# A change to a kernel

A Trainium2 kernel in raw Bass. Each change is traced through the code before it is run; then its result is given, and at the end why.

## The inputs

From the reference program:

~~~python
D_MODEL = 1024
BATCH = 1
SEQ = 256
DEPTH = 2
HEAD_DIM = 64
NA_HEADS = 8
GQA_Q_HEADS = 8
GQA_KV_HEADS = 2
GRID_W = 64
NA_WIN_ROWS = 8
NA_WIN_COLS = 16
SWA_WINDOW = 128
SWA_BLOCK = 128
ROPE_THETA = 10000.0
PEER_HEADS = 8
PEER_N_KEYS = 128
PEER_N_EXPERTS = PEER_N_KEYS * PEER_N_KEYS
PEER_TOPK = 16
PEER_KEY_DIM = 256
PEER_CHUNK = 128
N_BRANCH = 2
EPS = 1e-6
NA_WIDTH = NA_HEADS * HEAD_DIM
GQA_Q_WIDTH = GQA_Q_HEADS * HEAD_DIM
GQA_KV_WIDTH = GQA_KV_HEADS * HEAD_DIM
IN_SPLITS = (NA_WIDTH, 2 * NA_WIDTH, 3 * NA_WIDTH,
             3 * NA_WIDTH + GQA_Q_WIDTH,
             3 * NA_WIDTH + GQA_Q_WIDTH + GQA_KV_WIDTH,
             3 * NA_WIDTH + GQA_Q_WIDTH + 2 * GQA_KV_WIDTH)
IN_COLS = IN_SPLITS[-1] + N_BRANCH * D_MODEL
CTX_LEN = 256
D_MIX = D_MODEL
W_ATTN = D_MIX // 4
W_FOURIER = D_MIX // 4
W_CONV = D_MIX // 4
W_POOL = D_MIX // 4
N_Q_HEADS = W_ATTN // HEAD_DIM
N_KV_HEADS = 2
Q_PER_KV = N_Q_HEADS // N_KV_HEADS
N_FOURIER_HEADS = 4
def setup_inputs(seed=0):
    out = dict(first_inputs(seed))
    for name, value in second_inputs(seed + 1).items():
        if name != "x":
            out[name + "_2"] = value
    return out
def setup_inputs(seed=0):
    import zlib
    import numpy as np
    out = dict(_drawn_inputs(seed))
    spreads = {}
    factors = {'norm_mix': 6.101,
     'gate_bias': 8.0,
     'qk_norm': 7.759,
     'na_rpb': 3.153,
     'swa_sink': 8.0,
     'norm_ffn': 5.435,
     'g_norm1_2': 5.109,
     'g_norm2_2': 10.591,
     'q_norm_g_2': 8.0,
     'k_norm_g_2': 8.0,
     'conv_dw_b_2': 55.588,
     'conv_ln_g_2': 64.0,
     'conv_ln_b_2': 64.0,
     'pool_scale_2': 7.326}
    for name, (base, spread) in spreads.items():
        noise = np.random.default_rng([zlib.crc32(name.encode()), seed]).standard_normal(out[name].shape)
        drawn = base * np.exp(spread * noise) if base else spread * noise
        out[name] = __import__('jax').numpy.asarray(drawn.astype(out[name].dtype))
    for name, factor in factors.items():
        out[name] = (out[name] * factor).astype(out[name].dtype)
    return out
~~~

## The kernel

This version passes the check below. Parts that the changes do not touch are left out, as marked.

~~~python
import math
from contextlib import ExitStack
import numpy as np
import concourse.bass as bass
from concourse import mybir
FP32 = mybir.dt.float32
U32 = mybir.dt.uint32
ALU = mybir.AluOpType
ACT = mybir.ActivationFunctionType
AX = mybir.AxisListType
P = 128
D = 1024
KD = D // P
T = 256
TT = T // P
DEPTH = 2
EPS = 1e-6
HD = 64
NA_HEADS = 8
GQA_HEADS = 8
GRID_W = 64
GRID_H = T // GRID_W
WIN_ROWS, WIN_COLS = 8, 16
SWA_WINDOW = 128
THETA = 10000.0
KEYS = 128
TOPK = 16
PEER_HEADS = 8
HALVES = 2 * PEER_HEADS
CONV = 31
CONV_PAD = CONV // 2
POOL_WINDOWS = (2, 4, 8, 16)
D_FF = 2816
KF = D_FF // P
N_MOD = 6 * KD
# ... lines 36 to 42 stand in the diff
TM_WIDE = WIDE
MOD_PAD = P // WIDE
MOD_ROUNDS = N_MOD // (WIDE * WIDE)
MOD_STEPS = MOD_ROUNDS * KD
MOD_FIRST, MOD_NORM = (0, 3), (3, 3)
MOD_UNITS = [[u for u in range(N_GATE) if l == 0 or u not in (4, 8, 12)] for l in range(DEPTH)]
MOD_TURN, MOD_MERGE, MOD_QUERY = 1, 1, 3
MOD_AHEAD = 2
GQA_ORDER = [h for pair in zip(range(4), range(4, 8)) for h in pair]
ATT2_ORDER = [0, 2, 1, 3]
def columns(parts):
    at, out = 0, {}
    for name, n in parts:
        out[name] = (at, n)
        at += n
    return out, at
C1, C1_N = columns([
    ("ones_d", P), ("head_mean", P), ("rot1", P), ("ident", P), ("iota16", TOPK), ("eps", 1), ("cond", 2 * KD)]
    + [(f"{n}{l}", w) for l in range(DEPTH) for n, w in (
        ("b_mod", N_MOD), ("g_mix", KD), ("g_ffn", KD), ("g_qk", 4), ("gate_bias", N_GATE), ("sink", GQA_HEADS),
        ("sub_keys", 2 * KEYS))]
    + [("cos1", 2 * T), ("sin1", 2 * T), ("swa_mask", 2 * T), ("na_mask", 2 * T)])
C1_FIXED = C1["cos1"][0]
C2, C2_N = columns([(f"{n}{l}", w) for l in range(DEPTH) for n, w in (
    ("g1", KD), ("g2", KD), ("g_q", 1), ("g_k", 1), ("dw_w", 2 * CONV), ("dw_b", 2),
    ("ln_g", 2), ("ln_b", 2), ("pool_scale", 2))] + [
    ("ones_c", P), ("dft_d", 2 * P), ("dft_n", 2 * TT * T), ("pool", len(POOL_WINDOWS) * TT * T),
    ("rot2", P), ("cos2", 2 * T), ("sin2", 2 * T)])
C2_VECTORS = C2["ones_c"][0]
C2_CONTEXT = C2["rot2"][0]
TILES_MIX1 = N_MOD * KD + (N_QK1 + N_V1 + N_GATE) * KD + 2 * KD * 4 + KD * KD + HALVES * KD
TILES_MIX2 = (N_FM2 + TM_WIDE) * KD + 4 + 2 + 4 + KD * KD
TILES_FFN2 = 2 * KF * KD + KD * KF
TILES_CONTEXT = (TILES_MIX2, TILES_FFN2 + 2 * KD)
TILES_L2 = (N_FM2 + TM_WIDE) * KD + 4 + 4 + 2 + KD * KD + 2 * KF * KD + KD * KF
def blocks(tiles):
    return -(-tiles // BT)
ENDS = [sum(blocks(TILES_MIX1 + TILES_CONTEXT[m]) for m in range(l + 1)) for l in range(DEPTH)]
N_BLOCKS = -(-sum(blocks(TILES_MIX1 + TILES_CONTEXT[l]) + blocks(TILES_L2) for l in range(DEPTH)) // RING) * RING
# ... lines 82 to 88 stand in the diff
Y_AT = 4
UP_AT = 8
SIDE_AT = 2
DIAGS = 8
CONTEXT_AT = (8, 4)
FFN_AT, FFO_AT = 18, 84
def beside(l, n):
    q, last = divmod(n, GROUP)
    beat = q - CONTEXT_AT[1]
    if l == 0 or last != GROUP - 1 or q % TILE_GROUPS < 2 * Y_AT:
        return False
    return FFO_AT <= beat < FFO_AT + 2 * KD or FFN_AT <= beat < FFO_AT and q % 2 == 1
def last_beside(l, t):
    return max(n for n in range(t * SLOTS, (t + 1) * SLOTS) if beside(l, n))
ON_PE = [[n for n in range(PICKS) if not beside(l, n)] for l in range(DEPTH)]
PLACE = [{n: p for p, n in enumerate(ON_PE[l])} for l in range(DEPTH)]
CONTEXT_FM = (5, 6, 7, 8, 0, 1, 2, 3, 4)
CONTEXT_UNITS = 8
TOKEN_FM = (5, 6, 7, 8, 0, 1, 2, 3, 4)
NORMS_AFTER = 8
TAPS_FIRST = 22
TAPS_BEFORE = {4: 3, 5: 4, 6: 4, 7: 4, 8: 3}
TAPS_THEN = 10
TAPS_LAST = 3
MIX_BEFORE = ("dft", "dft", "pool")
OUT_BESIDE = 4
OUT_BEFORE_PW, OUT_AFTER_PW = {("G1", 2): (2, 3), ("G0", 3): (6,), ("G1", 3): (7,)}, ((0, 1), (4, 5))
MIX_BETWEEN = {("G0", 0): ("dft",), ("G1", 0): ("pool",), ("G0", 1): ("mean",), ("G1", 1): ("four", "four"), ("G0", 2): ("var",),
               ("G1", 2): ("plin", "plin")}
PAIRS_AHEAD = 2
PROBS = 2 * (PAIRS_AHEAD + 1)
def context_items(l):
    beats = {}
    def put(beat, name, n=1):
        beats.setdefault(beat, []).extend([name] * n)
    if l == 0:
        put(2, "cnorm")
        for i in range(N_FM2):
            put(14 + 2 * i, "cfm")
        for j in range(3):
            put(27 + 2 * j, "chn")
        for t in range(TT):
            put(34 + 3 * t, "ctm")
        for u in range(CONTEXT_UNITS):
            put(38 + 3 * u, "cS")
            put(47 + 3 * u, "cT")
            put(51 + 3 * u, "cO")
        for beat, name in ((61, "cmean"), (64, "cdft"), (67, "cdft"), (70, "cpool"), (73, "cdft"), (74, "cpool"),
                           (77, "cfour"), (78, "cfour"), (79, "cplin"), (80, "cplin"), (81, "cvar"),
                           (89, "cpw"), (90, "cpw")):
            put(beat, name)
        for n in range(KD):
            put(94 + 2 * n, "cout")
    else:
        put(2, "cfnorm")
        for j in range(KF):
            put(FFN_AT + 3 * j, "cffn")
            put(FFN_AT + 3 * j + 1, "cffn")
        for n in range(KD):
            put(FFO_AT + 2 * n, "cffo")
        for beat, name in ((107, "cknorm"), (116, "ckey"), (117, "cval"), (120, "ckn")):
            put(beat, name)
    return beats
HEADS_FIRST = 4
LATE_PIECE = 3
def late_query(h):
    return (2 * KD * (h - HEADS_FIRST + 1) - 1) // LATE_PIECE
LATE_COPY = {late_query(h) + 1: h for h in range(HEADS_FIRST, PEER_HEADS)}
LATE_SCORE = {late_query(h) + 2: h for h in range(HEADS_FIRST, PEER_HEADS)}
LATE_END = max(LATE_SCORE)
# ... lines 159 to 165 stand in the diff
        nonlocal at
        table.setdefault(name, []).extend(range(at, at + n))
        at += n
    def attention(name, units, beside=None, layer=None):
        for kind, p in attention_order(units // 2)[PAIRS_AHEAD if beside else 0:]:
            if layer is not None:
                for between in MIX_BETWEEN.get((kind, p), ()):
                    add(f"{between}{layer}")
            if kind in "TO" or kind == "S" and beside:
                add(name + kind, 2)
            elif beside:
                add(beside)
    for l in range(DEPTH):
        for name, n in (("norm", 1), ("qk", 2), ("headnorm", 1), ("qk", 1), ("headnorm", 1), ("qk", 1), ("headnorm", 1),
                        ("qk", 1), ("headnorm", 1), ("qk", 1), ("headnorm", 1), ("attS", 2), ("qk", 1), ("headnorm", 2),
                        ("val", TT), ("attS", 2), ("rot", 2), ("val", 1), ("rot", 1)):
            add("att%dS" % l if name == "attS" else f"{name}{l}", n)
        attention(f"att{l}", N_GATE, f"gate{l}")
        add(f"branch{l}", 8)
        for name, n in (("out", 4), ("fnorm", 1)):
            add(f"{name}{l}", n)
        for name in QUERY_ORDER:
            add(f"{name}{l}")
        context = context_items(l)
        for q in range(GROUPS):
            if q in LATE_SCORE:
                add(f"score{l}")
            if q + 1 in LATE_COPY:
                add(f"query{l}")
            if q == ROWS_AT:
                add(f"rows{l}", 2)
            if q == TILE_GROUPS + UP_AT // GROUP:
                add(f"ytr{l}", 2)
            for name in context.get(q - CONTEXT_AT[l], ()):
                add(name)
        add(f"ytr{l}", 2)
    for l in range(DEPTH):
        for name, n in (("fm", 1), ("norm2_", 1), ("fm", NORMS_AFTER - 1), ("hn2_", 3), ("fm", N_FM2 - NORMS_AFTER),
                        ("tm", TT), ("rot2_", 2)):
            add(f"{name}{l}", n)
        for name in MIX_BEFORE:
            add(f"{name}{l}")
        attention(f"attx{l}", 8, layer=l)
        for name, n in (("pw", 2), ("out2_", KD - OUT_BESIDE), ("ffn", 1), ("fnorm2_", 1),
                        ("ffn", 2 * KF - 1), ("ffo", 8)):
            add(f"{name}{l}", n)
    return table
def attention_order(pairs):
    steps = [("S", p) for p in range(PAIRS_AHEAD)]
    for p in range(pairs):
        steps.append(("G0", p))
        steps.append(("T", p))
        if p + PAIRS_AHEAD < pairs:
            steps.append(("S", p + PAIRS_AHEAD))
        steps.append(("G1", p))
        steps.append(("O", p))
    return steps
ITEMS = item_table()
def program(nc, stream, consts1, consts2, x_in, ctx_in, na_bias, experts, out):
    ctx = ExitStack()
    with ctx:
        def sb(name, shape, dt=FP32):
            return ctx.enter_context(nc.sbuf_tensor(name, shape, dt))
        ring = sb("ring", [P, RING, BT, P])
        x1 = sb("x1", [P, KD, T])
        h1 = sb("h1", [P, KD, T])
        c1 = sb("c1", [P, C1_FIXED])
        lent = sb("lent", [P, C1_N - C1_FIXED])
        xc = sb("xc", [P, KD, T])
        key_c = sb("key_c", [P, DEPTH, T])
        val_c = sb("val_c", [P, DEPTH, TT, P])
        small = sb("small", [P, 4 * 512])
        mx = sb("mx", [P, PROBS, 2])
        neg_mx = sb("neg_mx", [P, PROBS, 2])
        total = sb("total", [P, PROBS, 2])
        sink_e = sb("sink_e", [P, PROBS, 2])
        arena = sb("arena", [P, ARENA])
        work = [ctx.enter_context(nc.psum_tensor(f"work{b}", [P, 512], FP32)) for b in range(4)]
        sc_t = sb("sc_t", [P, KD, MOD_PAD])
        mod_row = sb("mod_row", [P, 2, 512])
        mods = sb("mods", [P, DEPTH, N_MOD, 2])
        acc = ctx.enter_context(nc.psum_tensor("acc", [P, 2 * D], FP32))
        y_acc = [acc[:, t * D:(t + 1) * D] for t in range(TT)]
        tok = [acc[:, D:2 * D].rearrange("p (k t) -> p k t", t=P), h1[:, :, 0:P]]
        used = [0]
        def carve(*shape):
            n = math.prod(shape)
            view = arena[:, used[0]:used[0] + n]
            used[0] += n
            assert used[0] <= ARENA, used[0]
# ... lines 256 to 263 left out
        after_norms = used[0]
        used[0] = 0
        merged = carve(KD, T)
        mtmp = carve(2, 2 * T)
        used[0] = 14 * T
        gates = carve(N_GATE, T)
        o1 = carve(8, T)
        assert used[0] <= after_norms
        used[0] = after_norms
# ... lines 273 to 279 left out
        used[0] = 0
        rows = carve(ROWS, 2 * D)
        down, up = rows[:, :, 0:D], rows[:, :, D:2 * D]
        lent_at = used[0]
# ... lines 284 to 286 left out
        sv = carve(2, TOPK)
        si_f = carve(2, TOPK)
        si = carve(2, TOPK).bitcast(U32)
        cand = carve(TOPK, TOPK)
        cand_rest = carve(TOPK * TOPK)
        top = carve(TOPK)
        sel = carve(TOPK).bitcast(U32)
        place_i = carve(2, TOPK).bitcast(U32)
        place_f = carve(2 * TOPK)
        eq = carve(2 * TOPK, TOPK)
        key = carve(2 * TOPK)
        expert_f = carve(TOPK)
        expert = carve(PICKS).bitcast(U32)
        expd = carve(PICKS)
        ssum = carve(HEADS)
        gate = carve(PICKS)
        dot = carve(PICKS)
        gel = carve(PICKS)
        diag = carve(DIAGS, P)
        y_row = carve(D)
        rnorm_f = carve(T)
        y_side = y_row
        spare_at = used[0]
        gx_at = spare_at - T - D - DIAGS * P
        gx = arena[:, gx_at:gx_at + KD * T].rearrange("p (k t) -> p k t", t=T)
        sq_part = eq[:, :, :].rearrange("p a b -> p (a b)")
        def lend(view, at, *shape):
            view = view[:, at:at + math.prod(shape)]
            return view.rearrange("p (a b) -> p a b", b=shape[1]) if len(shape) == 2 else view
        mod_flat = mod_row[:, :, :].rearrange("p a b -> p (a b)")
        c2_c = arena[:, lent_at:lent_at + C2_CONTEXT]
        c2_v = arena[:, spare_at:spare_at + C2_VECTORS]
        h_c = lend(lent, 0, KD, T)
        mix_c = h_c
        raw_c = lend(small, 0, 3, T)
        ca_c = lend(small, 4 * T, 2, T)
        f_c = ca_c
        cv_c = lend(small, 6 * T, 2, T)
        ab_c = lend(small, 0, TT, 2 * T)
        csq_c = lend(small, 0, 2, T)
        cs_c = lend(small, 2 * T, 2, T)
        p_c = lend(mod_flat, 0, TT, 2 * P)
        sq_c = lend(mod_flat, 0, 3, T)
        yf_c = lend(mod_flat, 2 * T, 2, T)
        prob_t_c = [lend(arena, lent_at + C2_CONTEXT, T)]
        assert C2_CONTEXT + T <= HALVES * T
        used[0] = spare_at
        glu_c = carve(2, T + 2 * CONV_PAD)
        zp_c = lend(arena, spare_at, 2, T)
        prob_c = [yf_c[:, 0, :], yf_c[:, 1, :], carve(T)]
        prob_t_c.append(carve(T))
        rs_c = [lend(small, 3 * T, T), prob_c[2], prob_t_c[1]]
        gs1_c = carve(KD)
        gs2_c = carve(KD)
        gains_c = arena[:, used[0] - 2 * KD:used[0]]
        silu_c = lend(small, 6 * T, 2, T)
        key_raw_c = lend(mod_flat, 0, T)
        key_sq_c = lend(mod_flat, T, T)
        key_rs_c = lend(mod_flat, 2 * T, T)
        def hid_c(j):
            return arena[:, lent_at + j * T:lent_at + (j + 1) * T] if j < HALVES \
                else small[:, (j - HALVES) * T:(j - HALVES + 1) * T]
        used[0] = 0
        h2 = carve(KD, T)
        mix = carve(KD, T)
        gs1 = carve(KD)
        gs2 = carve(KD)
        rnorm2 = carve(T)
        silu_a = carve(2, T)
        glu = carve(2, T + 2 * CONV_PAD)
        raw2 = carve(2, T)
        key2 = carve(2 * T)
        sq2 = carve(3, T)
        rs2 = carve(3, T)
        rtmp2 = carve(2 * T)
        v2 = carve(2 * TT, P)
        p2 = carve(TT, 2 * P)
        f2 = carve(2, T)
        ca = carve(2, T)
        cv = carve(2, T)
# ... lines 367 to 375 stand in the diff
        cs = carve(2, T)
        hid = carve(KF, T)
        csq = lend(small, 6 * T, 2, T)
        ab = lend(small, 0, TT, 2 * T)
        zp = lend(small, 4 * T, 2, T)
        def k1(name, l=""):
            at, n = C1[f"{name}{l}"]
            return c1[:, at:at + n] if at < C1_FIXED else lent[:, at - C1_FIXED:at - C1_FIXED + n]
        def k2(name, l="", view=c2):
            at, n = C2[f"{name}{l}"]
            return view[:, at:at + n]
        sems = {}
        def sem(name):
            if name not in sems:
                sems[name] = ctx.enter_context(nc.semaphore(name))
            return sems[name]
        block_full = [sem(f"block_full{s}") for s in range(RING)]
        block_free = [sem(f"block_free{s}") for s in range(RING)]
        rows_full = [sem(f"rows_full{s}") for s in range(ROWS)]
        rows_free = [sem(f"rows_free{s}") for s in range(ROWS)]
        bank_full = sem("bank_full")
        bank_free = [sem(f"bank_free{b}") for b in range(4)]
        def copied(eng, name, j):
            m = ITEMS[name][j]
            eng.wait_ge(bank_free[m % 4], m // 4 + 1)
        class Steps:
            def __init__(self, eng, name):
                self.eng, self.own, self.n = eng, f"{name}_step", {}
            def step(self, ins, name=None, last=True):
                name = name or self.own
                self.n[name] = self.n.get(name, 0) + 1
                ins.then_inc(sem(name), 1)
                if last:
                    self.eng.wait_ge(sem(name), self.n[name])
            def need(self, name, n):
                self.eng.wait_ge(sem(name), n)
            def full(self, name, j=0):
                m = ITEMS[name][j]
                self.eng.wait_ge(bank_full, m + 1)
                return work[m % 4]
            def free(self, ins, name, j=0):
                m = ITEMS[name][j]
                ins.then_inc(bank_free[m % 4], 1)
                self.eng.wait_ge(bank_free[m % 4], m // 4 + 1)
        block = ctx.enter_context(nc.Block())
        def units1(l):
            out_ = []
            for h in range(NA_HEADS + GQA_HEADS):
                base = HD * (h % 2)
                r = slice(base, base + HD)
                na = h < NA_HEADS
                q = qk1[r, h // 2 if na else 8 + (h - NA_HEADS) // 2, :]
                k = qk1[r, 4 + h // 2 if na else 12, :]
                v0 = h * HD if na else NA_HEADS * HD + base
                out_.append(dict(q=[q[:, 0:P], q[:, P:T]], k=k, nk=T,
                                 v=[v1[:, t, v0:v0 + HD] for t in range(TT)],
                                 bias=bias1[:, h, :] if na else k1("swa_mask"),
                                 sink=None if na else k1("sink", l)[:, h - NA_HEADS:h - NA_HEADS + 1],
                                 o=o1[r, h // 2, :], base=base))
            return out_
        def units2():
            out_ = []
            for i in range(4 * TT):
                s = 2 * (i // (2 * TT)) + i % 2
                t = i // 2 % TT
                base = HD * (s % 2)
                r = slice(base, base + HD)
                c = slice(t * P, (t + 1) * P)
                out_.append(dict(q=[raw2[r, s // 2, c]], k=key2[r, :], nk=2 * T,
                                 v=[v2[:, kt, base:base + HD] for kt in range(2 * TT)],
                                 bias=None, sink=None, o=mix[r, s // 2, c], base=base))
            return out_
        def score_bank(u):
            return acc[:, (u % 4) * 2 * T:(u % 4 + 1) * 2 * T]
        def unit_c(u):
            s, t = divmod(u, TT)
            base = HD * (s % 2)
            return s // 2, slice(base, base + HD), slice(t * P, (t + 1) * P)
        @block.sync
        def _(sp):
            sp.dma_start(x1[:, :, :], x_in.rearrange("k p t -> p k t")).then_inc(sem("x_loaded"), 16)
            sp.wait_ge(sem("x_loaded"), 16)
            for s in range(RING):
                sp.dma_start(ring[:, s, :, :].rearrange("p a b -> p (a b)"), stream[s, :, :])\
                  .then_inc(block_full[s], 16)
            with sp.Fori(1, N_BLOCKS // RING) as i:
                for s in range(RING):
                    sp.wait_ge(block_free[s], i)
                    sp.dma_start(ring[:, s, :, :].rearrange("p a b -> p (a b)"),
                                 stream[bass.ds(i * RING + s, 1), :, :].rearrange("a p n -> p (a n)"))\
# ... lines 466 to 470 left out
        def _(pool):
# ... lines 472 to 474 left out
            for l in range(DEPTH):
# ... lines 476 to 489 left out
                for n in range(PICKS):
                    if n % TOPK == 0:
                        pool.wait_ge(sem(f"picked{l}"), n // TOPK + 1)
                    if n == (LATE_END + 1) * GROUP + ROWS:
# ... lines 494 to 498 left out
                    m = l * PICKS + n
                    if m >= ROWS:
                        pool.wait_ge(rows_free[m % ROWS], m // ROWS)
                    pool.indirect_dma_start(rows[:, m % ROWS, :], None, experts[l],
                                            bass.IndirectOffsetOnAxis(ap=expert[:, n:n + 1], axis=0))\
                        .then_inc(rows_full[m % ROWS], 16)
                pool.wait_ge(bank_full, ITEMS["cout" if l == 0 else "cffo"][KD - 1] + 1)
                m = (l + 1) * PICKS - 1
                if l:
                    pool.dma_start(c2[:, 0:C2_VECTORS], consts2[:, 0:C2_VECTORS]).then_inc(sem("c2_loaded"), 16)
                    pool.wait_ge(rows_full[m % ROWS], 16 * (m // ROWS + 1))
                    pool.dma_start(c2[:, C2_VECTORS:C2_N], consts2[:, C2_VECTORS:C2_N]).then_inc(sem("c2_rest"), 16)
# ... lines 511 to 526 left out
        def _(pe):
# ... lines 528 to 536 left out
            def tile():
                b, j = divmod(at[0], BT)
                if j == 0:
                    pe.wait_ge(block_full[b % RING], 16 * (b // RING + 1))
                at[0] += 1
                return ring[:, b % RING, j, :]
            def read(n=1):
                for end in range(at[0] - n + 1, at[0] + 1):
                    if end % BT == 0:
                        b = end // BT - 1
                        late = any(last - RING <= b < last for last in ENDS)
                        (kept if late else owed).append(block_free[b % RING])
            def tiles(n):
                b, j = divmod(at[0], BT)
                assert j + n <= BT
                if j == 0:
                    pe.wait_ge(block_full[b % RING], 16 * (b // RING + 1))
                at[0] += n
                return ring[:, b % RING, j:j + n, :].rearrange("p a b -> p (a b)")
# ... lines 556 to 659 left out
            for l in range(DEPTH):
# ... lines 661 to 687 left out
                mod_steps(MOD_NORM[l])
                units = units1(l)
                def head_sums(j):
                    w = 2 * T if j < 6 else T
                    b = bank(f"headnorm{l}", j)
                    pe.wait_ge(sem("sq_head"), 7 * l + j + 1)
                    mm(b[:, 0:w], k1("head_mean"), sq1[:, j, 0:w], inc=bank_full)
                def scores_of(p):
                    pe.wait_ge(sem(f"qk_normed{l}"), 4)
                    score_pair(f"att{l}", units, p)
                def rotate(j):
                    w = 2 * T if j < 2 else T
                    b = bank(f"rot{l}", j)
                    pe.wait_ge(sem(f"qk_normed{l}"), 5 + j)
                    src = qk1[:, 8 + 2 * j:10 + 2 * j, :].rearrange("p a b -> p (a b)")
                    mm(b[:, 0:w], k1("rot1"), src[:, 0:w], inc=bank_full)
                def behind_pair(j):
                    if j:
                        head_sums(j - 1)
                    if j == 5:
                        scores_of(0)
                pairs(f"qk{l}", N_QK1, KD, lambda k: h1[:, k, :], first=f"h_mix{l}", after=behind_pair)
                head_sums(6)
                wide = [bank(f"val{l}", t) for t in range(TT)]
                for k in range(KD):
                    w = tiles(WIDE)
                    for t in range(TT):
                        mm(wide[t][:, :], h1[:, k, t * P:(t + 1) * P], w, k == 0, k == KD - 1,
                           inc=bank_full if k == KD - 1 else None)
                    read(WIDE)
                scores_of(1)
                rotate(0)
                rotate(1)
                b = bank(f"val{l}", TT)
                ws = [tile() for _ in range(KD)]
                for t in range(TT):
                    for k in range(KD):
                        mm(b[:, t * P:(t + 1) * P], h1[:, k, t * P:(t + 1) * P], ws[k], k == 0, k == KD - 1,
                           inc=bank_full if (t == TT - 1 and k == KD - 1) else None)
                read(KD)
                rotate(2)
                attention(f"att{l}", units, prob, prob_t, (f"rotated{l}", 3, f"val{l}", TT),
                          f"gate{l}", mod_beside)
                mod_steps(MOD_TURN)
                copied(pe, f"att{l}O", 15)
                for j in range(4):
                    for half in range(2):
                        b = bank(f"branch{l}", 2 * j + half)
                        for a in range(2):
                            group(b[:, a * T:(a + 1) * T], 4, lambda k: o1[:, 4 * half + k, :], a == 1)
                    if j == 0:
                        mod_turn(0)
                mod_steps(MOD_MERGE)
                mod_turn(1)
                pe.wait_ge(sem("merged"), 4 * (l + 1))
                pairs(f"out{l}", KD, KD, lambda k: merged[:, k, :])
                sk = k1("sub_keys", l)
                def query(h):
                    b = bank(f"query{l}", h - 1)
                    for half in range(2):
                        for k in range(KD):
                            mm(b[:, half * T:(half + 1) * T], tile(), h1[:, k, :], k == 0, k == KD - 1,
                               inc=bank_full if (half == 1 and k == KD - 1) else None)
                            read()
                def score(h):
                    b = bank(f"score{l}", h - 1)
                    copied(pe, f"query{l}", h - 1)
                    for t in range(TT):
                        for half in range(2):
                            i = 2 * t + half
                            mm(b[:, i * KEYS:(i + 1) * KEYS], qp[:, 2 * h + half, t * P:(t + 1) * P],
                               sk[:, half * KEYS:(half + 1) * KEYS], inc=bank_full if i == 3 else None)
                def first_rows():
                    pe.wait_ge(sem("mod_set"), MOD_ROUNDS * (l + 1))
                    for k in range(KD):
                        transpose_to(tok[0][:, k, :], h1[:, k, 0:P], k1("ident"), sem("tok") if k == KD - 1 else None)
                def second_rows():
                    for a in range(2):
                        b = bank(f"rows{l}", a)
                        for i in range(4):
# ... lines 768 to 774 stand in the diff
                    at_diag = PLACE[l][n]
                    pe.wait_ge(sem(f"weighed{l}"), n + 1)
                    pe.wait_ge(rows_full[s], 16 * ((l * PICKS + n) // ROWS + 1))
                    half_done = sem("half_summed") if n == PICKS - 1 else None
                    for a in range(2):
                        mm(y_acc[t][:, a * 512:(a + 1) * 512], diag[:, at_diag % DIAGS, :], up[:, s, a * 512:(a + 1) * 512],
                           j == 0, j == SLOTS - 1 and (l == 0 or t == TT - 1), inc=rows_free[s] if a else half_done)
                def late_queries():
                    for h in range(HEADS_FIRST, PEER_HEADS):
                        b = bank(f"query{l}", h - 1)
                        for half in range(2):
                            for k in range(KD):
                                mm(b[:, half * T:(half + 1) * T], tile(), h1[:, k, :], k == 0, k == KD - 1,
                                   inc=bank_full if (half == 1 and k == KD - 1) else None)
                                read()
                                yield
                ahead = at[0]
                assert ahead % BT == 0 and WIDE * WIDE == BT == 2 * KD
                at[0] += MOD_AHEAD * BT
                first_block = at[0] // BT
                ws = [tile() for _ in range(2 * KD)]
                behind = at[0]
                def first_query_raw():
                    sum_of_part(f"fnorm{l}", 2 * l + 2)
                    b = bank(f"q0_{l}", 0)
                    for half in range(2):
                        for k in range(KD):
                            if half == 0:
                                pe.wait_ge(sem("gx"), l * KD + k + 1)
                            mm(b[:, half * P:(half + 1) * P], ws[half * KD + k], gx[:, k, 0:P],
                               k == 0, k == KD - 1, inc=bank_full if (half == 1 and k == KD - 1) else None)
                        if half == 0:
                            sum_of_last(f"fnorm{l}", f"sq_ffn{l}")
                def first_query():
                    b = bank(f"q0_{l}", 1)
                    for half in range(2):
                        for k in range(KD):
                            if half == 0 and k < KD // 2:
                                pe.wait_ge(sem(f"h_ffn{l}"), k + 1)
                            elif half == 0:
                                pe.wait_ge(sem("h_ffn_pool"), l * (KD // 2) + k + 1 - KD // 2)
                            mm(b[:, half * P:(half + 1) * P], ws[half * KD + k], h1[:, k, P:2 * P],
                               k == 0, k == KD - 1, inc=bank_full if (half == 1 and k == KD - 1) else None)
                def first_score(t):
                    b = bank(f"s0_{l}", t)
                    copied(pe, f"q0_{l}", t)
                    for half in range(2):
                        mm(b[:, half * KEYS:(half + 1) * KEYS], qp[:, half, t * P:(t + 1) * P],
                           sk[:, half * KEYS:(half + 1) * KEYS], inc=bank_full if half else None)
                first_query_raw()
                at[0] = ahead
                mod_steps(1)
                first_score(0)
                mod_steps(MOD_AHEAD - 1)
                at[0] = behind
                mod_steps(MOD_QUERY - MOD_AHEAD)
                assert mod_at[0] == MOD_STEPS
                first_query()
                owed.append(block_free[first_block % RING])
                mod_turn(2)
                query(1)
                first_score(1)
                first_rows()
                for h in range(2, HEADS_FIRST):
                    query(h)
                    score(h - 1)
                score(HEADS_FIRST - 1)
                late = late_queries()
                def add_side(t):
                    m = l * PICKS + last_beside(l, t)
                    pe.wait_ge(rows_free[m % ROWS], m // ROWS + 1)
                    for a in range(2):
                        mm(y_acc[t][:, a * 512:(a + 1) * 512], k1("ident"), y_side[:, a * 512:(a + 1) * 512],
                           False, t < TT - 1, inc=sem(f"summed{l}") if a else None)
                def add_up(t, a):
                    b = bank(f"ytr{l}", 2 * t + a)
                    pe.wait_ge(sem(f"y_row{l}"), 2 * t + a + 1)
                    for i in range(4):
                        transpose_to(b[:, i * P:(i + 1) * P], y_row[:, (4 * a + i) * P:(4 * a + i + 1) * P],
                                     k1("ident"), bank_full if i == 3 else None)
# ... lines 855 to 992 left out
                for t in range(TT):
                    if t:
                        pe.wait_ge(sem(f"dotted{l}"), TILE_GROUPS)
                    for j in range(SLOTS):
# ... lines 997 to 1002 left out
                        if l and n == PICKS - 2 * GROUP:
# ... lines 1004 to 1163 left out
            at_end = N_BLOCKS // RING * 16
            for s in range(RING):
# ... lines 1166 to 1169 left out
        def _(act):
# ... lines 1171 to 1218 left out
            for l in range(DEPTH):
# ... lines 1220 to 1284 left out
                def weigh_slots(ns):
                    c = slice(ns[0], ns[-1] + 1)
                    A.step(f(gel[:, c], dot[:, c], ACT.Gelu))
                    for n in ns:
# ... lines 1289 to 1293 left out
                        if place >= DIAGS:
                            m = l * PICKS + ON_PE[l][place - DIAGS]
                            act.wait_ge(rows_free[m % ROWS], m // ROWS + 1)
# ... lines 1297 to 1444 left out
                def sums_out(t, a):
                    m = l * PICKS + (t + 1) * SLOTS - 1
# ... lines 1447 to 1450 left out
                    elif l == 0 or t == TT - 1:
                        act.wait_ge(rows_free[m % ROWS], m // ROWS + 1)
# ... lines 1453 to 1584 left out
        def _(dve):
# ... lines 1586 to 1638 left out
            for l in range(DEPTH):
# ... lines 1640 to 1767 left out
                def dots(q):
# ... lines 1769 to 1774 left out
                    for n in range(q * GROUP, (q + 1) * GROUP):
                        m = l * PICKS + n
                        V.need(f"rows_full{m % ROWS}", 16 * (m // ROWS + 1))
                        row = down[:, m % ROWS, :].rearrange("p (k t) -> p k t", t=P)
# ... lines 1779 to 1782 left out
                def add_beside(n):
                    t, j = divmod(n, SLOTS)
                    m = l * PICKS + n
                    V.need(f"weighed{l}", n + 1)
                    V.need(f"rows_full{m % ROWS}", 16 * (m // ROWS + 1))
                    if not any(beside(l, m) for m in range(t * SLOTS, n)):
                        if t:
                            V.full(f"ytr{l}", 2 * t - 1)
                        ins = v.tensor_scalar(y_side, up[:, m % ROWS, :], gel[:, n:n + 1], None, ALU.mult)
                    else:
                        ins = stt(y_side, up[:, m % ROWS, :], gel[:, n:n + 1], y_side, ALU.mult, ALU.add)
                    ins.then_inc(rows_free[m % ROWS], 1)
                    V.need(f"rows_free{m % ROWS}", m // ROWS + 1)
# ... lines 1796 to 2072 left out
def stream_parts(a):
# ... lines 2074 to 2081 left out
    def put_mixers(l, order, out_beside=0):
# ... lines 2083 to 2087 left out
        put(np.concatenate([w[:, 384:512], w[:, 1280:1536], np.zeros((D, (TM_WIDE - N_TM2) * P), w.dtype)], axis=1),
# ... lines 2089 to 2096 left out
        t = tiles_of(a["w_out_2"][l][head_columns(0, ATT2_ORDER) + list(range(256, D))], "n").reshape(KD, KD, P, P)
# ... lines 2098 to 2177 left out
def first_constants(a):
    v = {}
    v["ones_d"] = np.full((P, P), 1.0 / D)
# ... lines 2181 to 2212 left out
def second_constants(a):
# ... lines 2214 to 2253 left out
    return pack(C2, C2_N, v)
# ... lines 2255 to 2261 left out
def kernel(**inputs):
# ... lines 2263 to 2280 left out
    return np.ascontiguousarray(r.results[0]["out"].reshape(D, T).T.reshape(1, T, D))
~~~

## The check

Each version is built for the chip and then run in the instruction-level simulator with its race detector on. The run must end, and the outputs must be finite and agree with the reference within bounds. A version can fail by a data race, a semaphore race, a deadlock, NaN or inf, wrong values, a read of memory that it has not written, or a refusal by the build. The simulator fills memory that was never written with NaN and refuses most reads of bytes that still belong to an earlier tile.

## Change 1, to the kernel above

~~~diff
--- before.py
+++ after.py
@@ -36,7 +36,7 @@
 SCALE = HD ** -0.5
 MASKED = -1e30
 BT = 16
-RING = 4
+RING = 5
 N_QK1, N_V1, N_GATE = 13, 5, 2 * KD
 N_FM2, N_TM2 = 9, 3
 WIDE = 4
@@ -82,7 +82,7 @@
 SLOTS = PEER_HEADS * TOPK
 PICKS = TT * SLOTS
 HEADS = TT * PEER_HEADS
-ROWS = 8
+ROWS = 7
 GROUP = 2
 GROUPS = PICKS // GROUP
 TILE_GROUPS = SLOTS // GROUP
@@ -159,7 +159,7 @@
 ROWS_AT = late_query(PEER_HEADS - 1)
 RANKED = (2, 5, 8)
 QUERY_ORDER = ["q0_", "s0_", "q0_", "query", "s0_"] + ["query", "score"] * (HEADS_FIRST - 2) + ["score"]
-ARENA = 30960
+ARENA = 28912
 def item_table():
     at, table = 0, {}
     def add(name, n=1):
@@ -367,9 +367,9 @@
         prob2 = carve(PROBS, 2 * T)
         gx2 = carve(KD, T + 2)
         raw_bias = carve(2, 1)
-        assert used[0] <= lent_at
+        c2_at = max(used[0], lent_at)
         sq_part2 = rs2[:, 0, :]
-        c2 = arena[:, lent_at:lent_at + C2_N]
+        c2 = arena[:, c2_at:c2_at + C2_N]
         used[0] = lent_at + C2_N
         prob2_t = carve(2, 2 * T)
         yf = carve(2, T)
@@ -768,7 +768,7 @@
                             transpose_to(b[:, i * P:(i + 1) * P], h1[:, 4 * a + i, P:2 * P], k1("ident"),
                                          bank_full if i == 3 else None)
                 def slot(n):
-                    if PICKS - 5 <= n < PICKS - 1:
+                    if PICKS - 1 - RING <= n < PICKS - 1:
                         owed.append(kept.pop(0))
                     t, j = divmod(n, SLOTS)
                     s = (l * PICKS + n) % ROWS
~~~

### Trace

1. The hunks, in order.
 - `RING` 4→5: buffer `ring`, semaphores `block_full`/`block_free`, and the `N_BLOCKS` rounding.
 - `ROWS` 8→7: buffer `rows`, `rows_full`/`rows_free`, `lent_at`, and the Pool test `n == (LATE_END + 1) * GROUP + ROWS`.
 - `ARENA` 30960→28912.
 - `c2` moves to `c2_at = max(used[0], lent_at)` and the assert goes. The next line, `used[0] = lent_at + C2_N`, is unchanged.
 - `slot(n)` test becomes `PICKS - 1 - RING <= n`: `owed`/`kept`.

2. Space. One ring slot is BT·P = 16·128 = 2048 floats. The arena loses 2048 floats. The SBUF sum does not move.

3. Ring counts. Does `kept` still empty exactly? `late = any(last - RING <= b < last ...)` keeps 5 blocks per layer. The slot test covers n = 250..254, which is five pops. Before, it was 251..254 for four. The first refill of slot s waits `block_free[s] >= 1`, and `N_BLOCKS` stays a multiple of RING. The look-ahead reaches two blocks past `ahead` plus one, inside five slots. The counts agree.

4. Row counts. Gather m uses row m % 7 and waits `rows_free[m % 7] >= m // 7`; m = 7 waits for 1 on row 0. Consumers wait `16 * (m // ROWS + 1)` with the same divisor: m = 256 uses row 4 and waits for 16·37. PE or `add_beside` frees each row once. The order of `dots` against `slot` is partly left out; the printed counts are consistent.

5. The moved `c2`. `rows` is 7·2048 = 14336, so `lent_at` = 14336. The mixer-2 carves from 0, as running totals: h2 2048, mix 4096, gains 4112, rnorm2 4368, silu_a 4880, glu (572) 5452, raw2 5964, key2 6476, sq2 7244, rs2 8012, rtmp2 8524, v2 9036, p2 9548, f2 10060, ca 10572, cv 11084, prob2 (6·512) 14156, gx2 (8·258) 16220, raw_bias 16222. The old assert was 16222 <= 16384. Now `c2_at` = 16222, which is 1886 above `lent_at`.

6. Size of `c2`. Vectors take 2·88 = 176, ones_c ends at 304, dft_d at 560, dft_n at 1584, pool at 3632, rot2 at 3760, cos2 at 4272, sin2 at 4784. So `c2` spans arena 16222..21006.

7. Do the next carves begin beyond 21006? `used[0]` = 14336 + 4784 = 19120. `prob2_t` takes 19120..20144, `yf` 20144..20656, `cs` 20656..21168, `hid` 21168..26800. Thus `prob2_t` lies on c2 columns 2898..3922: the upper part of pool, all of rot2, and the start of cos2. `yf` and `cs` lie on the rest of cos2 and sin2. The arena bound 28912 holds for this chain; the mixer-1 total depends on left-out carves.

8. Is the overlap live? `c2` is loaded once, under `if l:`, and serves both layers of the second part. In layer 0 the order is S, S, G0, T, S, G1, O. `MIX_BETWEEN[("G1", 0)]` is "pool", so the second pool product is issued after T(0). T(0)'s result is copied from its PSUM bank into `prob2_t` by another engine; those lines are left out, but that is the buffer's purpose. Four windows of 512 columns put windows 2 and 3 at 2608..3632, so the first 512 columns of `prob2_t` (2898..3410) strike both.

9. Does a wait order that copy against the pool product? T takes work items m and m+1, and pool takes m+2. A bank for m+2 needs the release of m-2, not of T's copies; O is what needs the copies. S(2) uses score banks `u % 4`, those of pair 0. No printed wait covers the pair. The Trainium skill states that engines are independent and that unsynchronised access to the same memory is a hazard. The overlapping accesses are therefore unordered if the second pool item reads windows 2 or 3, as its split suggests; the exact operand is left out.

10. Apart from timing, layer 1 reads `k2("rot2")` and the cos/sin tables after layer 0 wrote `prob2_t`, `yf` and `cs` there. Those values are finite and wrong on every schedule.

11. The last waits before the rest-of-`c2` DMA are for PE's `cffo` item and the last gather's `rows_full`, not for its use. It now reaches `lent_at` + 6670 rather than 4784, further into the pick scratch. Whether it reaches `gel` or `diag` depends on carves 284 to 286, so that stays a second possible race.

12. The ring and row changes close. The leftover `used[0] = lent_at + C2_N` does not: constants and `prob2_t` share bytes. Wrong values are certain by layer 1, but the detector should meet the unordered pool read in layer 0, or the constant load, first. The forecast is a data race, with wrong values next.

Verdict before the run: it fails with a data race (chance of passing: 4 in 100).

### Result

The version failed with a data race.

~~~text
RaceCondition: Single-core race (core 0)
WRITE(arena) without proper synchronization with prior op READ(arena) which is PE instruction #3581, but this WRITE is only synchronized with PE instructions through #3573.
Prior Instruction I-7807 :  PE Matmult out=[dt.float32@work0_set:[[512, 128], [1, 256]]] in=[dt.float32@arena_set+19086:[[28912, 128], [1, 256]], dt.float32@arena_set+9420:[[28912, 128], [1, 128]]] start_tensor_calc=False stop_tensor_calc=True tile_size=(128, 128) tile_position=(0, 0) 
Current Instruction I-14187 : ACT Activation wait:S[bank_full]>=383 out=[dt.float32@arena_set+19120:[[28912, 128], [1, 512]]] in=[dt.float32@work2_set:[[512, 128], [1, 512]], 0, 1, 0] func=ActivationFunctionType.Copy  update:S[bank_free2]++1
~~~

## Trying a fix

Step 7 found it. The ACT write at 19120 is `prob2_t`; the PE read at 19086..19342 is column 2864 of the moved `c2`, pool window 2, with `p2` at 9420. ACT is ordered only through #3573, before #3581. The following carve must start after `c2`.

~~~diff
--- before.py
+++ after.py
@@ -371,5 +371,5 @@
         sq_part2 = rs2[:, 0, :]
         c2 = arena[:, c2_at:c2_at + C2_N]
-        used[0] = lent_at + C2_N
+        used[0] = c2_at + C2_N
         prob2_t = carve(2, 2 * T)
         yf = carve(2, T)
~~~

The carves now start at 21006: `prob2_t` ends at 22030, `yf` at 22542, `cs` at 23054 and `hid` at 28686, under the 28912 of `ARENA`. None touches `c2`. The risk left is the load of `c2` up to 21006 while late picks still read scratch such as `gate` or `gel`; the left-out carves are likely large enough to keep those above it. Shifted `hid` also meets old scratch, likely long dead. Chance of passing: 80 in 100.

The patched version passed the check.

The run confirms that `prob2_t` carved from the end of `c2` removes the fault, and that the space fits; the patched version was not run on a chip. It cures: the bytes are disjoint, no order is added, and the whole change stays, with nothing given up. The forecast's view that left-out carves keep `gate` and `gel` above the load is a guess; the pass shows only that no race was met there.

## Why change 1 failed

Both bases had been the same: in the passing kernel `c2` began at `lent_at`, so the cursor set from `lent_at` stood exactly at its end. Once the two differ, every carve after it begins too low by that difference, here 1886 columns.

Two views of one arena that overlap share bytes, and with no barrier between them nothing but a wait orders two engines on them. Counting `ITEMS` makes the first `attx0T` item 382 and the second `pool0` item 384, so ACT's wait for the former cannot cover the latter. This rule comes from the code and the message. The Trainium skill's overview page adds that unsynchronised access to the same memory is a real hazard between engines, so a chip can be harmed too (not run).

The trace in hindsight. The forecast before the run was right. Steps 5 to 9 decided it, and they hold.

Steps 8 and 9 assumed the copy into `prob2_t` and the split of pool windows, whose lines are left out. The message confirms both for window 2.

Step 11 left a doubt about the constant load reaching the pick scratch. The patched version keeps `c2` at 16222..21006, exactly as traced, and passed, so the simulator found no race there. Step 10's damaged layer-1 tables were never reached by a run, and the patched version lacks that overlap.

To carry over. When a view's base in a hand-carved arena moves, recompute the cursor that follows from the new base. Then check whether buffers carved after it cover bytes that any engine still has to read: a wait would order the accesses, but it would not keep constants that are needed again in the next layer.
